# A change to a kernel

A Trainium2 kernel in Tile for eight cores. Each change is traced through the code before it is run; then its result is given, and at the end why.

## The inputs

From the reference program:

~~~python
D_MODEL = 1024
BATCH = 1
SEQ = 512
DEPTH = 1
CHUNK = 64
MIX_A_WIDTH = D_MODEL // 2
MIX_B_WIDTH = D_MODEL - MIX_A_WIDTH
A_GROUPS = 8
A_GROUP_DIM = MIX_A_WIDTH // A_GROUPS
A_BLOCK = 128
B_HEADS = 8
B_HEAD_DIM = MIX_B_WIDTH // B_HEADS
B_LEFT_CHUNKS = 8
B_BAND = (B_LEFT_CHUNKS + 1) * CHUNK
REL_CLIP = 128
PEER_HEADS = 8
PEER_NKEYS = 128
PEER_EXPERTS = PEER_NKEYS * PEER_NKEYS
PEER_QDIM = 256
PEER_HALF = PEER_QDIM // 2
PEER_TOPK = 16
PEER_TOKEN_BLOCK = 128
IN_COLS = 2 * MIX_A_WIDTH + 3 * MIX_B_WIDTH
EPS = 1e-6
NEG_INF = -1e30
kernel_name = "hybrid_gmlp_chunkattn_peer_block"
_drawn_inputs = setup_float32
def setup_float32(seed: int = 0) -> dict:
    key = jax.random.key(0)
    ks = jax.random.split(key, 16)
    f32 = jnp.float32
    nrm = lambda k, shape, sc: jax.random.normal(k, shape, f32) * sc
    return {
        "x": nrm(ks[0], (BATCH, SEQ, D_MODEL), 1.0),
        "ln_mix_g": 1.0 + nrm(ks[1], (DEPTH, D_MODEL), 0.02),
        "w_in": nrm(ks[2], (DEPTH, D_MODEL, IN_COLS), D_MODEL ** -0.5),
        "gmlp_norm_g": 1.0 + nrm(ks[3], (DEPTH, MIX_A_WIDTH), 0.02),
        "gmlp_w_s": nrm(ks[4], (DEPTH, A_GROUPS, A_BLOCK, A_BLOCK), A_BLOCK ** -0.5),
        "gmlp_b_s": 1.0 + nrm(ks[5], (DEPTH, A_GROUPS, A_BLOCK), 0.1),
        "q_norm_g": 1.0 + nrm(ks[6], (DEPTH, B_HEAD_DIM), 0.02),
        "k_norm_g": 1.0 + nrm(ks[7], (DEPTH, B_HEAD_DIM), 0.02),
        "rel_bias": nrm(ks[8], (DEPTH, B_HEADS, 2 * REL_CLIP + 1), 0.1),
        "w_out": nrm(ks[9], (DEPTH, D_MODEL, D_MODEL), D_MODEL ** -0.5),
        "ln_ffn_g": 1.0 + nrm(ks[10], (DEPTH, D_MODEL), 0.02),
        "peer_w_query": nrm(ks[11], (DEPTH, D_MODEL, PEER_HEADS * PEER_QDIM), D_MODEL ** -0.5),
        "peer_sub_keys": nrm(ks[12], (DEPTH, PEER_HEADS, 2, PEER_NKEYS, PEER_HALF), PEER_HALF ** -0.5),
        "peer_u": nrm(ks[13], (DEPTH, PEER_EXPERTS, D_MODEL), D_MODEL ** -0.5),
        "peer_v": nrm(ks[14], (DEPTH, PEER_EXPERTS, D_MODEL), 0.1),
    }
def setup_float32(seed=0):
    import zlib
    import numpy as np
    out = dict(_drawn_inputs(seed))
    spreads = {}
    factors = {'ln_mix_g': 3.742,
     'gmlp_norm_g': 23.152,
     'q_norm_g': 8.0,
     'k_norm_g': 8.0,
     'rel_bias': 23.138,
     'ln_ffn_g': 64.0,
     'gmlp_b_s': 3.573}
    for name, (base, spread) in spreads.items():
        noise = np.random.default_rng([zlib.crc32(name.encode()), seed]).standard_normal(out[name].shape)
        drawn = base * np.exp(spread * noise) if base else spread * noise
        out[name] = __import__('jax').numpy.asarray(drawn.astype(out[name].dtype))
    for name, factor in factors.items():
        out[name] = (out[name] * factor).astype(out[name].dtype)
    return out
def setup_inputs():
    return {k: jnp.asarray(v).astype(jnp.bfloat16) for k, v in setup_float32(0).items()}
~~~

## The kernel

This version passes the check below.

~~~python
import collections
import contextlib
import concourse.bass as bass
from concourse import mybir
F32 = mybir.dt.float32
BF = mybir.dt.bfloat16
FR = mybir.dt.float32r
FH = mybir.dt.float16
U32 = mybir.dt.uint32
I32 = mybir.dt.int32
AF = mybir.ActivationFunctionType
ALU = mybir.AluOpType
AX = mybir.AxisListType
ET = mybir.EngineType
GROUPS = [list(range(8))]
EPS = 1e-6
NT = 3
NEG = -1e30
STARTS = [0, 16, 24, 29, 33, 36, 38, 40] + list(range(42, 50))
COUNTS = [16, 8, 5, 4, 3, 2, 2, 2]
def input_shard_spec():
    c = ("core_a", "core_b", "hbm")
    return {
        "gmlp_norm_g": (None, c),
        "gmlp_w_s": (None, c, None, None),
        "gmlp_b_s": (None, c, None),
        "rel_bias": (None, c, None),
        "peer_w_query": (None, None, c),
        "peer_sub_keys": (None, c, None, None, None),
        "peer_u": (None, c, None),
        "peer_v": (None, c, None),
    }
def kernel(tc, ins, outs):
    with tc.manual_schedule(engines={ET.PE, ET.Activation, ET.DVE, ET.SP}):
        _body(tc, ins, outs)
def _body(tc, ins, outs):
    nc = tc.nc
    V, S, P, T, Y = nc.vector, nc.scalar, nc.gpsimd, nc.tensor, nc.sync
    def exchange(out, in_, stream, behind=(), **kw):
        block = nc.cur_bb.bb.instructions
        n = len(block)
        with tc.collective(replica_groups=GROUPS, shared_outs=[out], sems=1, stream=stream) as cc:
            (sem,) = cc.sems
            inc = cc.remote_dma_broadcast_einops(out, in_, remote_sem=sem, **kw)
            cc.wait_inc(sem, inc, acquire=[out])
        for first in behind:
            after(first, next(i for i in block[n:] if i.engine == ET.Pool), "ahead of the exchange on its engine")
        return block[-1]
    def inst(i):
        return i if isinstance(i, mybir.Instruction) else i.ins
    def after(first, then, reason):
        tc.add_manual_dep(inst(then), inst(first).name, mybir.DependencyInfo(mybir.DependencyClass.Sync, mybir.DependencyReason.DATA), reason=reason)
    with contextlib.ExitStack() as st:
        sb = st.enter_context(tc.tile_pool(name="sb", bufs=1))
        tk = st.enter_context(tc.tile_pool(name="tk", bufs=1))
        ps = st.enter_context(tc.tile_pool(name="ps", bufs=1, space=bass.MemoryType.PSUM))
        dr = st.enter_context(tc.tile_pool(name="dr", bufs=1, space=bass.MemoryType.DRAM))
        def psA(shape, dt, name):
            return ps.tile(shape, dt, name=name, tag="A", bufs=2)
        def psB(shape, dt, name):
            return ps.tile(shape, dt, name=name, tag="B", bufs=2)
        def psC(shape, dt, name):
            return ps.tile(shape, dt, name=name, tag="C", bufs=2)
        def psU(shape, dt, name):
            return ps.tile(shape, dt, name=name, tag="U", bufs=2)
        early = contextlib.ExitStack()
        er = early.enter_context(tc.tile_pool(name="early", bufs=1))
        first = contextlib.ExitStack()
        fr = first.enter_context(tc.tile_pool(name="first", bufs=1, side="right"))
        fill = collections.deque()
        def F(engines):
            for e in engines:
                if fill:
                    fill.popleft()(e)
        pid = S.partition_id()
        idb = sb.tile([128, 128], BF, name="idb")
        P.memset(idb[:], 1.0)
        P.affine_select(out=idb[:], in_=idb[:], pattern=[[-1, 128]], compare_op=ALU.is_equal, fill=0.0, base=0, channel_multiplier=1)
        flip = er.tile([128, 128], BF, name="flip")
        P.memset(flip[:], 1.0)
        P.affine_select(out=flip[:], in_=flip[:], pattern=[[1, 128]], compare_op=ALU.is_equal, fill=0.0, base=-127, channel_multiplier=1)
        vecs = sb.tile([32, 128], BF, name="vecs")
        V.memset(vecs[:], 0.0)
        x = [er.tile([128, 1024], BF, name="xin", tag="big", bufs=8) for _ in range(4)]
        def load_x(a):
            Y.dma_start(out=x[a][:], in_=ins["x"][0][128 * a:128 * a + 128, :])
        win = fr.tile([128, 8, 5, 64], BF, name="win")
        def load_w(eng, index, j):
            eng.dma_start(
                out=win[:, :, j, :],
                in_=ins["w_in"][0][:, bass.ds(index * 64 + 512 * j, 64)].rearrange("(k p) c -> p k c", p=128),
            )
        for j in (2, 3, 4):
            load_w(S, pid, j)
        rb = er.tile([1, 257], BF, name="rb")
        load_x(0)
        Y.dma_start(out=rb[:], in_=ins["rel_bias"][0])
        load_x(1)
        dum = sb.tile([1, 8], F32, name="dum")
        V.memset(dum[:], 0.0)
        S.activation(out=dum[:, 0:1], in_=dum[:, 1:2], func=AF.Gelu_apprx_tanh)
        pidy = Y.partition_id()
        load_w(Y, pidy, 0)
        load_w(Y, pidy, 1)
        ones = sb.tile([32, 128], F32, name="ones")
        V.memset(ones[:], 1.0)
        eps = sb.tile([128, 1], F32, name="eps")
        V.memset(eps[:], EPS)
        onesb = sb.tile([128, 128], BF, name="onesb")
        V.memset(onesb[:], 1.0)
        pw = sb.tile([128, 8], F32, name="pw")
        V.memset(pw[:], -0.5)
        idz = sb.tile([32, 32], BF, name="idz")
        V.tensor_copy(idz[:], idb[0:32, 0:32])
        cst = sb.tile([128, 2, 16], BF, name="cst")
        for j in range(16):
            V.memset(cst[:, 0, j:j + 1], float(STARTS[j]))
            V.memset(cst[:, 1, j:j + 1], float(STARTS[j] - (STARTS[j - 1] if j else 0)))
        sel = sb.tile([128, 3, 16], BF, name="sel")
        V.memset(sel[:], 0.0)
        with nc.allow_low_precision(reason="sum of one-hots"):
            V.tensor_reduce(out=sel[:, 1, :], in_=idb[:].rearrange("p (r t) -> p t r", t=16), axis=AX.X, op=ALU.add)
        erow = er.tile([1, 640], BF, name="erow")
        V.memset(erow[:, 639:640], 0.0)
        V.tensor_copy(erow[:, 0:383], rb[:, 256:257].to_broadcast([1, 383]))
        rev = bass.AP(rb[:].tensor, rb[:, 256:257].offset, [list(rb[:].ap[0]), [-1, 256]])
        V.tensor_copy(erow[:, 383:639], rev)
        escr = dr.tile([1, 640], BF, name="escr")
        Y.dma_start(out=escr[:], in_=erow[:])
        load_x(2)
        load_x(3)
        wsr = er.tile([128, 128], BF, name="wsr")
        Y.dma_start(out=wsr[:], in_=ins["gmlp_w_s"][0, 0])
        sk = er.tile([128, 2, 128], BF, name="sk")
        gvb = er.tile([128, 64], BF, name="gvb")
        Y.dma_start(out=gvb[:], in_=ins["gmlp_norm_g"][0].partition_broadcast(128))
        UT = sb.tile([128, 16, 8, 128], BF, name="UT")
        for i in range(NT):
            Y.dma_start_transpose(out=UT[:, i], in_=ins["peer_u"][0][128 * i:128 * i + 128, :])
            if i == 0:
                biasr = er.tile([128, 512], BF, name="biasr")
                eap = escr[:]
                bias_in = Y.dma_start(out=biasr[:], in_=bass.AP(eap.tensor, eap.offset, [[1, 128], [1, 512]]))
        P.dma_start(out=vecs[0:8, :], in_=ins["ln_mix_g"][0].rearrange("(k p) -> k p", p=128))
        P.dma_start(out=vecs[17:18, 0:64], in_=ins["q_norm_g"][0:1, :])
        P.dma_start(out=vecs[18:19, 0:64], in_=ins["k_norm_g"][0:1, :])
        P.dma_start(out=vecs[8:16, :], in_=ins["ln_ffn_g"][0].rearrange("(k p) -> k p", p=128))
        P.dma_start(out=vecs[16:17, :], in_=ins["gmlp_b_s"][0])
        idf = sb.tile([128, 128], F32, name="idf")
        P.tensor_copy(idf[:], idb[:])
        idr = sb.tile([128, 128], FR, name="idr")
        P.tensor_copy(idr[:], idf[:])
        warm = psA([128, 8, 128], BF, "warm")
        def dummy(n):
            for i in range(n):
                T.transpose(warm[:, i % 8, :], idb[:], idb[:])
        dummy(18)
        def warmup(n):
            w = psU([128, 8, 128], BF, "u_p")
            for i in range(n):
                T.transpose(w[:, i % 8, :], idb[:], idb[:])
        gcol = sb.tile([128, 32], F32, name="gcol")
        def rsqrt_mean(out, ss, n):
            V.tensor_scalar(out=out, in0=ss, scalar1=1.0 / n, scalar2=EPS, op0=ALU.mult, op1=ALU.add)
            return P.tensor_tensor(out=out, in0=out, in1=pw[0:out.shape[0], 0:out.free_size()], op=ALU.pow)
        wp = fr.tile([128, 8, 5, 64], FR, name="wp")
        for j in (2, 3, 4):
            P.tensor_copy(wp[:, :, j, :], win[:, :, j, :])
        def cast_w(j):
            S.activation(out=wp[:, :, j, :], in_=win[:, :, j, :], func=AF.Copy)
        ssx = er.tile([128, 4], F32, name="ssx")
        rx = er.tile([128, 4], F32, name="rx")
        junk = er.tile([128, 1024], BF, name="junk")
        uvg = er.tile([128, 4, 2, 64], F32, name="uvg")
        qkv = er.tile([128, 4, 3, 64], F32, name="qkv")
        va = er.tile([128, 4, 64], BF, name="va")
        ssv = [er.tile([128, 2], F32, name=f"ssv{h}") for h in range(2)]
        ssvr = [er.tile([128, 8, 2], F32, name=f"ssvr{h}") for h in range(2)]
        xT = [fr.tile([128, 8, 256], FR, name=f"xT{h}") for h in range(2)]
        xts = {}
        def transpose_x(a):
            xts[a] = psB([128, 8, 128], BF, "xt_p")
            for k in range(8):
                T.transpose(xts[a][:, k, :], x[a][:, 128 * k:128 * k + 128], idb[:])
        def evac_x(a, k0=0, k1=8):
            h, j = a // 2, a % 2
            V.tensor_tensor(out=xT[h][:, k0:k1, 128 * j:128 * j + 128], in0=xts[a][:, k0:k1, :], in1=gcol[:, k0:k1].unsqueeze(2).to_broadcast([128, k1 - k0, 128]), op=ALU.mult)
        def evac_x_act(a):
            h, j = a // 2, a % 2
            for k in range(8):
                S.activation(out=xT[h][:, k, 128 * j:128 * j + 128], in_=xts[a][:, k, :], func=AF.Copy, scale=gcol[:, k:k + 1])
        def square_x(a):
            S.activation(out=junk[:], in_=x[a][:], func=AF.Square, accum_out=ssx[:, a:a + 1])
        pps = {}
        def project_part(a, pool, name, j0, j1):
            h, j = a // 2, a % 2
            pp = pool([128, 512], F32, name)
            for k in range(8):
                T.matmul(pp[:, 0:64 * (j1 - j0)], lhsT=xT[h][:, k, 128 * j:128 * j + 128], rhs=wp[:, k, j0:j1, :].rearrange("p j c -> p (j c)"), start=(k == 0), stop=(k == 7))
            return pp
        def project_qkv(a):
            pps[a, 1] = project_part(a, psU, "qkv_p", 2, 5)[:, 0:192]
        def project_uv(a):
            pps[a, 0] = project_part(a, psA, "uv_p", 0, 2)[:, 0:128]
        def project(a):
            pp = project_part(a, psA, "proj_p", 0, 5)
            pps[a, 0], pps[a, 1] = pp[:, 0:128], pp[:, 128:320]
        def proj_act(a):
            h, j = a // 2, a % 2
            S.activation(out=uvg[:, a, :, :].rearrange("p j c -> p (j c)"), in_=pps[a, 0], func=AF.Gelu_apprx_tanh, scale=rx[:, a:a + 1])
            S.activation(out=junk[:, 0:64], in_=uvg[:, a, 1, :], func=AF.Square, accum_out=ssv[h][:, j:j + 1])
        def proj_dve(a):
            V.tensor_scalar(out=qkv[:, a, :, :].rearrange("p j c -> p (j c)"), in0=pps[a, 1], scalar1=rx[:, a:a + 1], scalar2=None, op0=ALU.mult)
        gqk = er.tile([64, 1], F32, name="gqk")
        gm1 = er.tile([128, 1], F32, name="gm1")
        gm2 = er.tile([1, 1], F32, name="gm2")
        wT = er.tile([128, 128], FR, name="wT")
        kyT = er.tile([128, 2, 128], FR, name="kyT")
        gmax = sb.tile([128, 1], F32, name="gmax")
        gsc = er.tile([128, 8], F32, name="gsc")
        ginv = er.tile([128, 1], F32, name="ginv")
        cps = {}
        def consts_a():
            gcol2_p = psC([128, 32], BF, "gcol2_p")
            T.transpose(gcol2_p[:], vecs[:], idb[0:32, 0:32])
            V.tensor_copy(gcol[:, 8:32], gcol2_p[:, 8:32])
            V.tensor_tensor(out=gqk[:], in0=gcol[0:64, 17:18], in1=gcol[0:64, 18:19], op=ALU.mult)
            V.tensor_reduce(out=gm1[:], in_=gcol[:, 8:16], axis=AX.X, op=ALU.max, apply_absolute_value=True)
        def consts_w():
            wt_p = psC([128, 128], BF, "wt_p")
            T.transpose(wt_p[:], wsr[:], idb[:])
            V.tensor_copy(wT[:], wt_p[:])
            V.memset(wT[64:128, 0:64].bitcast(F32), 0.0)
        def consts_b():
            gm_p = psC([1, 128], F32, "gm_p")
            T.transpose(gm_p[:], gm1[:], idf[:])
            V.tensor_reduce(out=gm2[:], in_=gm_p[:], axis=AX.X, op=ALU.max)
        def consts_d():
            sk_p = psC([128, 2, 128], BF, "sk_p")
            T.transpose(sk_p[:, 0, :], sk[:, 0, :], idb[:])
            T.transpose(sk_p[:, 1, :], sk[:, 1, :], idb[:])
            V.tensor_copy(kyT[:], sk_p[:])
        def consts_c():
            gmx_p = psC([128, 1], F32, "gmx_p")
            T.matmul(gmx_p[:], lhsT=ones[0:1, :], rhs=gm2[:], start=True, stop=True)
            V.tensor_scalar(out=gmax[:], in0=gmx_p[:], scalar1=1e-30, scalar2=None, op0=ALU.max)
            V.reciprocal(ginv[:], gmax[:])
            V.tensor_scalar(out=gsc[:], in0=gcol[:, 8:16], scalar1=ginv[:], scalar2=None, op0=ALU.mult)
        xo = []
        def load_small():
            Y.dma_start(out=sk[:], in_=ins["peer_sub_keys"][0, 0].rearrange("h k d -> k h d"))
            for h in range(2):
                xh = er.tile([32, 1024], BF, name=f"xo{h}")
                for j in range(2):
                    Y.dma_start(out=xh[16 * j:16 * j + 16, :], in_=ins["x"][0][bass.ds(pidy * 16 + 128 * (2 * h + j), 16), :])
                xo.append(xh)
        wo = er.tile([128, 8, 1024], BF, name="wo")
        wq = er.tile([128, 8, 256], BF, name="wq")
        def load_wo(pieces, then=None):
            for i, hf in pieces:
                d = Y.dma_start(
                    out=wo[64 * hf:64 * hf + 64, 4 * i:4 * i + 4, :],
                    in_=ins["w_out"][0][512 * hf + 256 * i:512 * hf + 256 * i + 256, :].rearrange("(r p) d -> p r d", p=64),
                )
                if then is not None:
                    after(then, d, "the exchange goes first")
        def load_wq(then):
            d = Y.dma_start(out=wq[:], in_=ins["peer_w_query"][0].rearrange("(k p) c -> p k c", p=128))
            after(then, d, "the exchange goes first")
        U = []
        def load_u(n, then=None):
            for _ in range(min(n, 16 - NT - len(U))):
                i = NT + len(U)
                ui = er.tile([128, 1024], BF, name="ui", tag="big", bufs=8)
                d = Y.dma_start(out=ui[:], in_=ins["peer_u"][0][128 * i:128 * i + 128, :])
                if then is not None:
                    after(then, d, "the exchange goes first")
                U.append(ui)
        def ut(i):
            def f(eng):
                u_p = psU([128, 8, 128], BF, "u_p")
                for k in range(8):
                    T.transpose(u_p[:, k, :], U[i - NT][:, 128 * k:128 * k + 128], idb[:])
                if eng == "v":
                    V.tensor_copy(UT[:, i], u_p[:])
                else:
                    S.activation(out=UT[:, i], in_=u_p[:], func=AF.Copy)
            return f
        for i in range(NT, 16):
            fill.append(ut(i))
        kT = er.tile([64, 512], FR, name="kT")
        rq, kn, qT, qkps = {}, {}, {}, {}
        pows = []
        kTs = []
        def norm_a(h):
            t0, t1 = 2 * h, 2 * h + 2
            sq = er.tile([128, 2, 2, 64], F32, name="sq", bufs=2)
            V.tensor_tensor(out=sq[:], in0=qkv[:, t0:t1, 0:2, :], in1=qkv[:, t0:t1, 0:2, :], op=ALU.mult)
            r = er.tile([128, 2, 2], F32, name="rqk", bufs=2)
            V.tensor_reduce(out=r[:].rearrange("p j a -> p a j"), in_=sq[:], axis=AX.X, op=ALU.add)
            V.tensor_scalar(out=r[:], in0=r[:], scalar1=1.0 / 64.0, scalar2=EPS, op0=ALU.mult, op1=ALU.add)
            for j in (1, 0):
                pows.append(P.tensor_tensor(out=r[:, j, :], in0=r[:, j, :], in1=pw[:, 0:2], op=ALU.pow))
            rq[h] = r
            qk_p = (psB if h else psC)([64, 2, 256], F32, "qk_p")
            for j in range(2):
                T.transpose(qk_p[:, 0, 128 * j:128 * j + 128], qkv[:, t0 + j, 0, :], idf[:])
            qkps[h] = qk_p
        def norm_q(h):
            q = er.tile([64, 256], FR, name="qT", bufs=2)
            V.tensor_scalar(out=q[:], in0=qkps[h][:, 0, :], scalar1=gqk[:], scalar2=0.125, op0=ALU.mult, op1=ALU.mult)
            qT[h] = q
        def norm_v(h):
            V.tensor_copy(va[:, 2 * h:2 * h + 2], qkv[:, 2 * h:2 * h + 2, 2, :])
        def norm_b(h):
            t0, t1 = 2 * h, 2 * h + 2
            kn[h] = kk = er.tile([128, 2, 64], F32, name="kn", bufs=2)
            V.tensor_tensor(out=kk[:], in0=qkv[:, t0:t1, 1, :], in1=rq[h][:, 1, :].unsqueeze(2).to_broadcast([128, 2, 64]), op=ALU.mult)
        def norm_c(h):
            kk = kn[h]
            for j in range(2):
                T.transpose(qkps[h][:, 1, 128 * j:128 * j + 128], kk[:, j, :], idf[:])
            kTs.append(S.activation(out=kT[:, 256 * h:256 * h + 256], in_=qkps[h][:, 1, :], func=AF.Copy))
        mix = [er.tile([128, 2, 128], F32, name=f"mix{h}") for h in range(2)]
        sps, prs, dens, maxes = {}, {}, {}, []
        def att_s(a):
            h, j = a // 2, a % 2
            n = 128 * (a + 1)
            s_p = psA([128, 512], F32, "s_p")
            T.matmul(s_p[:, 0:n], lhsT=qT[h][:, 128 * j:128 * j + 128], rhs=kT[:, 0:n], start=True, stop=True)
            sps[a] = s_p
        def att_max(a):
            h, j = a // 2, a % 2
            n = 128 * (a + 1)
            ss = er.tile([128, 512], F32, name="ss", bufs=2)
            V.scalar_tensor_tensor(out=ss[:, 0:n], in0=sps[a][:, 0:n], scalar=rq[h][:, 0, j:j + 1], in1=bias[:, 512 - n:512], op0=ALU.mult, op1=ALU.add)
            nmx = er.tile([128, 1], F32, name="nmx", bufs=2)
            den = er.tile([128, 1], F32, name="den", bufs=2)
            maxes.append(V.tensor_reduce(out=nmx[:], in_=ss[:, 0:n], axis=AX.X, op=ALU.max, negate=True))
            pr = er.tile([128, 512], BF, name="pr", bufs=2)
            S.activation(out=pr[:, 0:n], in_=ss[:, 0:n], func=AF.Exp, bias=nmx[:], accum_out=den[:])
            prs[a], dens[a] = pr, den
        def att_t(a):
            pT_p = (psB if h else psC)([128, 4, 128], BF, "pT_p")
            for i in range(a + 1):
                T.transpose(pT_p[:, i, :], prs[a][:, 128 * i:128 * i + 128], idb[:])
            pT = er.tile([128, 4, 128], BF, name="pT", bufs=2)
            V.tensor_copy(pT[:, 0:a + 1, :], pT_p[:, 0:a + 1, :])
            rden = er.tile([128, 1], F32, name="rden", bufs=2)
            V.reciprocal(rden[:], dens[a][:])
            prs[a], dens[a] = pT, rden
        def att_o(a):
            h, j = a // 2, a % 2
            o_p = psC([128, 64], F32, "o_p")
            for i in range(a + 1):
                T.matmul(o_p[:], lhsT=prs[a][:, i, :], rhs=va[:, i, :], start=(i == 0), stop=(i == a))
            V.tensor_scalar(out=mix[h][:, j, 64:128], in0=o_p[:], scalar1=dens[a][:], scalar2=None, op0=ALU.mult)
        rvs, vns, vgs = {}, {}, {}
        def gate_g(h):
            vg = er.tile([128, 2, 64], F32, name="vg", bufs=1)
            V.tensor_tensor(out=vg[:], in0=uvg[:, 2 * h:2 * h + 2, 1, :], in1=gvb[:].unsqueeze(1).to_broadcast([128, 2, 64]), op=ALU.mult)
            vgs[h] = vg
        def gate_a(h):
            rv = er.tile([128, 2], F32, name="rv", bufs=2)
            V.tensor_reduce(out=rv[:], in_=ssvr[h][:].rearrange("p r f -> p f r"), axis=AX.X, op=ALU.add)
            rsqrt_mean(rv[:], rv[:], 512.0)
            rvs[h] = rv
        def gate_b(h):
            vn = er.tile([128, 2, 64], FR, name="vn", bufs=2)
            V.tensor_tensor(out=vn[:], in0=vgs[h][:], in1=rvs[h][:].unsqueeze(2).to_broadcast([128, 2, 64]), op=ALU.mult)
            vns[h] = vn
        def gate_c(h):
            t0, t1 = 2 * h, 2 * h + 2
            vn = vns[h]
            sp_p = psC([128, 2, 64], F32, "sp_p")
            T.matmul(sp_p[:].rearrange("p a c -> p (a c)"), lhsT=wT[:], rhs=vn[:].rearrange("p a c -> p (a c)"), start=True, stop=True)
            V.scalar_tensor_tensor(out=mix[h][:, :, 0:64], in0=sp_p[:], scalar=gcol[:, 16:17], in1=uvg[:, t0:t1, 0, :], op0=ALU.add, op1=ALU.mult)
        mR = {}
        mixdone = []
        got_m = []
        def mix_t(h):
            m_p = (psB if h else psC)([128, 2, 128], F32, "m_p")
            for j in range(2):
                T.transpose(m_p[:, j, :], mix[h][:, j, :], idf[:])
            mT = er.tile([128, 8, 2, 2, 16], BF, name=f"mT{h}")
            m_v = m_p[:].rearrange("p a (s t) -> p s a t", t=16)
            V.tensor_copy(mT[:, :, 0], m_v)
            mixdone.append(V.tensor_tensor(out=mT[:, :, 1], in0=m_v, in1=mT[:, :, 0], op=ALU.subtract))
            m = er.tile([128, 8, 64], BF, name=f"mR{h}")
            got_m.append(exchange(m[:], mT[:].rearrange("p s h a t -> p s (h a t)"), "m", rearrange="R p S f -> S p R f", behind=(pows[1],)))
            mR[h] = m
        got_x = {}
        x1ps = {}
        x1n = {}
        x1T, xa, xgs, r1s, sqs = {}, {}, {}, {}, {}
        def x1_rest(h):
            x1_e(h)
            G(1)
            F("s")
            yield
            x1_b(h)
            yield
            F("s")
            G(1)
            x1_c(h)
            yield
        def x1_a(h):
            x1_p = psC([128, 8, 32], F32, "x1_p")
            for r in range(-1, 8):
                for k in range(8):
                    if r < 0:
                        T.matmul(x1_p[:, k, :], lhsT=xo[h][:, 128 * k:128 * k + 128], rhs=idz[:], start=(k == 0), stop=False)
                        continue
                    for part in range(2):
                        m = T.matmul(x1_p[:, k, :], lhsT=wo[:, r, 128 * k:128 * k + 128], rhs=mR[h][:, r, 32 * part:32 * part + 32], start=False, stop=(r == 7 and k == 7 and part == 1))
            x1ps[h] = x1_p
        def x1_e(h):
            x1_p = x1ps[h]
            sqx = er.tile([128, 8, 32], BF, name="sqx", bufs=2)
            S.activation(out=sqx[:], in_=x1_p[:], func=AF.Square)
            xg = er.tile([128, 8, 32], F32, name="xg", bufs=1)
            V.tensor_tensor(out=xg[:], in0=x1_p[:], in1=gsc[:].unsqueeze(2).to_broadcast([128, 8, 32]), op=ALU.mult)
            x1 = er.tile([128, 8, 32], FR, name=f"x1T{h}")
            S.activation(out=x1[:], in_=x1_p[:], func=AF.Copy)
            x1T[h] = x1
            xgs[h], sqs[h] = xg, sqx
        def x1_n(h):
            x1n[h] = sb.tile([32, 1024], F32, name=f"x1n{h}")
            for dh in range(2):
                n_p = psC([32, 512], F32, "n_p")
                for k in range(4):
                    T.matmul(n_p[:, 128 * k:128 * k + 128], lhsT=x1T[h][:, 4 * dh + k, :], rhs=idr[:], start=True, stop=True)
                S.activation(out=x1n[h][:, 512 * dh:512 * dh + 512], in_=n_p[:], func=AF.Copy)
        def x1_bc0():
            ss_p = psC([128, 32], F32, "ss_p")
            for k in range(8):
                T.matmul(ss_p[:], lhsT=onesb[:], rhs=sqs[0][:, k, :], start=(k == 0), stop=(k == 7))
            r1 = er.tile([128, 32], F32, name="r1b")
            S.activation(out=r1[:], in_=ss_p[:], func=AF.Sqrt, scale=1.0 / 1024.0, bias=eps[:])
            V.reciprocal(r1[:], r1[:])
            xb = er.tile([128, 8, 32], FH, name="xb0")
            xah = sb.tile([128, 8, 8, 32], FH, name="xa0")
            for i in range(2):
                k0, k1 = 4 * i, 4 * i + 4
                V.tensor_tensor(out=xb[:, k0:k1], in0=xgs[0][:, k0:k1], in1=r1[:].unsqueeze(1).to_broadcast([128, 4, 32]), op=ALU.mult)
                got_x[i] = exchange(xah[:, :, k0:k1, :].rearrange("p r k t -> p r (k t)"), xb[:, k0:k1].rearrange("p k t -> p (k t)"), "xX"[i], repeat="R p f -> S p R f", behind=(pows[1],))
            xa[0] = xah
        def x1_b(h):
            ssx_p = psC([32, 1], F32, "ssx_p")
            for k in range(8):
                T.matmul(ssx_p[:], lhsT=sqs[h][:, k, :], rhs=onesb[:, 0:1], start=(k == 0), stop=(k == 7))
            r1 = er.tile([32, 1], F32, name="r1", bufs=2)
            rsqrt_mean(r1[:], ssx_p[:], 1024.0)
            r1s[h] = r1
        def x1_c(h):
            dg = er.tile([32, 32], F32, name="dg", bufs=2)
            V.tensor_scalar(out=dg[:], in0=idf[0:32, 0:32], scalar1=r1s[h][:], scalar2=None, op0=ALU.mult)
            r1_p = psC([128, 32], F32, "r1_p")
            T.matmul(r1_p[:], lhsT=ones[:], rhs=dg[:], start=True, stop=True)
            xb = er.tile([128, 8, 32], FH, name=f"xb{h}")
            V.tensor_tensor(out=xb[:], in0=xgs[h][:], in1=r1_p[:].unsqueeze(1).to_broadcast([128, 8, 32]), op=ALU.mult)
            xah = sb.tile([128, 8, 8, 32], FH, name=f"xa{h}")
            exchange(xah[:].rearrange("p r k t -> p r (k t)"), xb[:].rearrange("p k t -> p (k t)"), "x", repeat="R p f -> S p R f", behind=(pows[1],))
            xa[h] = xah
        sc = {}
        qlast = []
        def query(h):
            qq_p = psA([128, 2, 256], F32, "qq_p")
            for k in range(8):
                for hf in range(2):
                    m = T.matmul(qq_p[:, hf, :], lhsT=wq[:, k, 128 * hf:128 * hf + 128], rhs=xa[h][:, :, k, :].rearrange("p r (a t) -> p a r t", a=2), start=(k == 0 and hf == 0), stop=(k == 7 and hf == 1))
            qq = er.tile([128, 2, 256], FR, name="qq", bufs=1)
            if h == 0:
                V.tensor_scalar(out=qq[:], in0=qq_p[:], scalar1=gmax[:], scalar2=None, op0=ALU.mult)
            else:
                S.activation(out=qq[:], in_=qq_p[:], func=AF.Copy, scale=gmax[:])
            return qq
        def scores(h, qq):
            sch = sb.tile([128, 2, 2, 128], F32, name=f"sc{h}")
            sc_p = psC([128, 2, 2, 128], F32, "sc_p")
            for j in range(2):
                for hf in range(2):
                    m = T.matmul(sc_p[:, j, hf, :], lhsT=qq[:, hf, 128 * j:128 * j + 128], rhs=kyT[:, hf, :], start=True, stop=True)
            S.activation(out=sch[:], in_=sc_p[:], func=AF.Copy)
            sc[h] = sch
            qlast.append(m)
        hT = [sb.tile([128, 16, 2, 128], BF, name=f"hT{h}") for h in range(2)]
        H = collections.deque()
        hp = [None]
        def h_unit(h, i):
            def f():
                if i % 2 == 0:
                    hp[0] = psA([128, 2, 256], F32, "h_p")
                for k in range(8):
                    T.matmul(hp[0][:, i % 2, :], lhsT=UT[:, i, k, :], rhs=xa[h][:, :, k, :].rearrange("p r (a t) -> p a r t", a=2), start=(k == 0), stop=(k == 7))
                if i % 2 == 1:
                    S.activation(out=hT[h][:, i - 1:i + 1].rearrange("p i a t -> p i (a t)"), in_=hp[0][:], func=AF.Gelu_apprx_tanh, scale=gmax[:])
            return f
        for h in range(2):
            for i in range(16):
                H.append((h, i, h_unit(h, i)))
        done_u = [16 - len(fill)]
        def G(n=1):
            for _ in range(min(n, len(H))):
                h, i, f = H.popleft()
                while fill and 16 - len(fill) <= i:
                    F("s")
                f()
        tks, sls = {}, {}
        def topk_a(h):
            v16 = tk.tile([128, 2, 2, 16], F32, name="v16", bufs=2)
            ix = tk.tile([128, 2, 16, 2], U32, name="ix", bufs=2)
            rows = [(a, hf) for a in range(2) for hf in range(2)]
            tmps = {}
            for step in range(5):
                for a, hf in rows:
                    row = sc[h][:, a, hf, :]
                    if step == 0:
                        V.max(v16[:, a, hf, 0:8], row)
                        yield
                    elif step == 1:
                        tmps[a, hf] = tk.tile([128, 128], F32, name="tmp", bufs=4)
                        V.match_replace(tmps[a, hf][:], v16[:, a, hf, 0:8], row, -3.0e38)
                        yield
                    elif step == 2:
                        V.max(v16[:, a, hf, 8:16], tmps[a, hf][:])
                        yield
                    elif step == 3:
                        V.max_index(ix[:, hf, 0:8, a], v16[:, a, hf, 0:8], row)
                        yield
                    else:
                        V.max_index(ix[:, hf, 8:16, a], v16[:, a, hf, 8:16], tmps[a, hf][:])
                        yield
            tks[h] = (v16, ix)
        def topk_b(h):
            v16, ix = tks[h]
            cand = tk.tile([128, 2, 50], F32, name="cand", bufs=2)
            for j, n in enumerate(COUNTS):
                V.tensor_tensor(out=cand[:, :, STARTS[j]:STARTS[j] + n], in0=v16[:, :, 1, 0:n], in1=v16[:, :, 0, j:j + 1].to_broadcast([128, 2, n]), op=ALU.add)
                yield
            V.tensor_tensor(out=cand[:, :, 42:50], in0=v16[:, :, 0, 8:16], in1=v16[:, :, 1, 0:1].to_broadcast([128, 2, 8]), op=ALU.add)
            yield
            best = tk.tile([128, 2, 16], F32, name="best", bufs=2)
            pos = tk.tile([128, 16, 2], U32, name="pos", bufs=2)
            tmp = tk.tile([128, 2, 50], F32, name="tmpc", bufs=2)
            for a in range(2):
                V.max(best[:, a, 0:8], cand[:, a, :])
                yield
            ixb = tk.tile([128, 2, 16, 2], BF, name="ixb", bufs=2)
            V.tensor_copy(ixb[:], ix[:])
            yield
            for a in range(2):
                V.match_replace(tmp[:, a, :], best[:, a, 0:8], cand[:, a, :], -3.0e38)
                yield
            di0 = tk.tile([128, 16, 2], BF, name="di0", bufs=2)
            V.tensor_copy(di0[:, 0:1, :], ixb[:, 0, 0:1, :])
            yield
            for a in range(2):
                V.max(best[:, a, 8:16], tmp[:, a, :])
                yield
            V.tensor_tensor(out=di0[:, 1:16, :], in0=ixb[:, 0, 1:16, :], in1=ixb[:, 0, 0:15, :], op=ALU.subtract)
            yield
            for a in range(2):
                V.max_index(pos[:, 0:8, a], best[:, a, 0:8], cand[:, a, :])
                yield
                V.max_index(pos[:, 8:16, a], best[:, a, 8:16], tmp[:, a, :])
                yield
            ee = tk.tile([128, 2, 16], F32, name="ee", bufs=2)
            V.tensor_tensor(out=ee[:], in0=best[:], in1=best[:, :, 0:1].to_broadcast([128, 2, 16]), op=ALU.subtract)
            yield
            tks[h] = (ixb, di0, pos, ee)
        def softmax_exp(h):
            ee = tks[h][3]
            S.activation(out=ee[:], in_=ee[:], func=AF.Tanh, scale=0.5)
        def topk_c(h):
            ixb, di0, pos, th = tks[h]
            ee = tk.tile([128, 2, 16], F32, name="ee2", bufs=2)
            V.tensor_scalar(out=ee[:], in0=th[:], scalar1=-1.0, scalar2=1.0, op0=ALU.mult, op1=ALU.add)
            yield
            V.reciprocal(ee[:], ee[:])
            yield
            V.scalar_tensor_tensor(out=ee[:], in0=th[:], scalar=1.0, in1=ee[:], op0=ALU.add, op1=ALU.mult)
            yield
            posb = tk.tile([128, 32], BF, name="posb", bufs=2)
            V.tensor_copy(posb[:], pos[:].rearrange("p k a -> p (k a)"))
            yield
            slot = tk.tile([128, 3, 2, 16], BF, name="slot", bufs=2)
            ge = tk.tile([128, 16, 32], BF, name="ge", bufs=1)
            V.tensor_tensor(out=ge[:], in0=posb[:].unsqueeze(1).to_broadcast([128, 16, 32]), in1=cs[:, 0], op=ALU.is_ge)
            yield
            m12 = tk.tile([128, 16, 2, 32], BF, name="m12", bufs=1)
            V.tensor_tensor(out=m12[:, :, 1, :], in0=ge[:], in1=cs[:, 1], op=ALU.mult)
            yield
            V.tensor_tensor(out=m12[:, :, 0, :].rearrange("p j (k a) -> p j k a", a=2), in0=ge[:].rearrange("p j (k a) -> p j k a", a=2), in1=di0[:].unsqueeze(2).to_broadcast([128, 16, 16, 2]), op=ALU.mult)
            yield
            for w in (8, 4, 2, 1):
                V.tensor_tensor(out=m12[:, 0:w], in0=m12[:, 0:w], in1=m12[:, w:2 * w], op=ALU.add)
                yield
            k2 = tk.tile([128, 32], BF, name="k2", bufs=2)
            V.tensor_tensor(out=k2[:], in0=posb[:], in1=m12[:, 0, 1], op=ALU.subtract)
            yield
            V.tensor_copy(slot[:, 0].rearrange("p a k -> p k a"), m12[:, 0, 0].rearrange("p (k a) -> p k a", a=2))
            yield
            m3 = tk.tile([128, 16, 32], BF, name="m3", bufs=1)
            m3v = m3[:].rearrange("p j (k a) -> p j k a", a=2)
            V.tensor_tensor(out=m3v, in0=k2[:].rearrange("p (k a) -> p k a", a=2).unsqueeze(1).to_broadcast([128, 16, 16, 2]), in1=iot[:, 0:16, 0:2].unsqueeze(2).to_broadcast([128, 16, 16, 2]), op=ALU.is_equal)
            yield
            es = tk.tile([128, 2], F32, name="es", bufs=2)
            V.tensor_reduce(out=es[:], in_=ee[:], axis=AX.X, op=ALU.add)
            yield
            V.tensor_tensor(out=m3v, in0=m3v, in1=ixb[:, 1].unsqueeze(2).to_broadcast([128, 16, 16, 2]), op=ALU.mult)
            yield
            V.reciprocal(es[:], es[:])
            yield
            for w in (8, 4, 2, 1):
                V.tensor_tensor(out=m3[:, 0:w], in0=m3[:, 0:w], in1=m3[:, w:2 * w], op=ALU.add)
                yield
                if w == 8:
                    V.tensor_tensor(out=slot[:, 2], in0=ee[:], in1=es[:].unsqueeze(2).to_broadcast([128, 2, 16]), op=ALU.mult)
                    yield
            V.tensor_copy(slot[:, 1].rearrange("p a k -> p k a"), m3[:, 0].rearrange("p (k a) -> p k a", a=2))
            yield
            sls[h] = slot
        srecv = {}
        def slots(h):
            slot = sls[h]
            ssend = tk.tile([16, 3, 8, 2, 16], BF, name="ssend", bufs=1)
            sp = psB([16, 3, 2, 128], BF, "slot_p")
            for q in range(3):
                for a in range(2):
                    T.transpose(sp[:, q, a, :], slot[:, q, a, :], idb[:])
            for q in range(3):
                V.tensor_copy(ssend[:, q], sp[:, q].rearrange("p a (s t) -> p s a t", t=16))
            sr = tk.tile([128, 3, 32], BF, name=f"srecv{h}")
            got_s = exchange(sr[:], ssend[:].rearrange("k q s a t -> k q (s a t)"), "s", rearrange="R k q (S t) -> S (R k) q t", behind=(mixdone[0],))
            srecv[h] = sr
            return got_s
        wrs, cr = {}, {}
        def w_prep(h):
            i1 = tk.tile([128, 32], I32, name="i1", bufs=2)
            V.tensor_copy(i1[:], srecv[h][:, 0, :])
            yield
            lo = tk.tile([128, 32], I32, name="lo", bufs=2)
            V.tensor_scalar(out=lo[:], in0=i1[:], scalar1=15, scalar2=None, op0=ALU.bitwise_and)
            yield
            hi = tk.tile([128, 32], I32, name="hi", bufs=2)
            V.tensor_scalar(out=hi[:], in0=i1[:], scalar1=4, scalar2=None, op0=ALU.logical_shift_right)
            yield
            lohi = tk.tile([128, 2, 32], BF, name="lohi", bufs=2)
            V.tensor_copy(lohi[:, 0], lo[:])
            yield
            V.tensor_copy(lohi[:, 1], hi[:])
            yield
            Rr = tk.tile([128, 16, 4, 8], BF, name="Rr", bufs=1)
            V.tensor_tensor(out=Rr[:], in0=lohi[:, 0].rearrange("p (g t) -> p g t", t=8).unsqueeze(1).to_broadcast([128, 16, 4, 8]), in1=iot[:, 0:16, :].unsqueeze(2).to_broadcast([128, 16, 4, 8]), op=ALU.is_equal)
            yield
            Cg = tk.tile([128, 8, 4, 8], BF, name="Cg", bufs=1)
            V.tensor_tensor(out=Cg[:], in0=lohi[:, 1].rearrange("p (g t) -> p g t", t=8).unsqueeze(1).to_broadcast([128, 8, 4, 8]), in1=iot[:, 0:8, :].unsqueeze(2).to_broadcast([128, 8, 4, 8]), op=ALU.is_equal)
            yield
            V.tensor_tensor(out=Cg[:], in0=Cg[:], in1=srecv[h][:, 2, :].rearrange("p (g t) -> p g t", t=8).unsqueeze(1).to_broadcast([128, 8, 4, 8]), op=ALU.mult)
            yield
            cr[h] = (Cg, Rr)
        ws_t = {}
        ab = {}
        def w_onehots(h, g):
            Cg, Rr = cr[h]
            A = lt.tile([128, 8, 16, 8], BF, name="A", bufs=3)
            Bm = lt.tile([128, 128, 8], BF, name="Bm", bufs=3)
            V.tensor_tensor(out=Bm[:], in0=srecv[h][:, 1, 8 * g:8 * g + 8].unsqueeze(1).to_broadcast([128, 128, 8]), in1=iot[:], op=ALU.is_equal)
            yield
            V.tensor_tensor(out=A[:], in0=Cg[:, :, g, :].unsqueeze(2).to_broadcast([128, 8, 16, 8]), in1=Rr[:, :, g, :].unsqueeze(1).to_broadcast([128, 8, 16, 8]), op=ALU.mult)
            ab[h, g] = (A, Bm)
            yield
        def w_mm(h, g):
            a = 2 * h + g // 2
            if g % 2 == 0:
                ws_t[a] = lt.tile([128, 8, 16, 16], BF, name="ws", bufs=2)
                wrs[a] = lt.tile([128, 8, 16, 16], BF, name="wr", bufs=4)
            A, Bm = ab[h, g]
            Av = A[:].rearrange("p c r t -> p (c r) t")
            for hh in range(2):
                w_p = psB([128, 4, 128], F32, "w_p")
                for t in range(4):
                    T.matmul(w_p[:, t, :], lhsT=Bm[:, :, 4 * hh + t], rhs=Av[:, :, 4 * hh + t], start=True, stop=True)
                o = 8 * (g % 2) + 4 * hh
                S.activation(out=ws_t[a][:].rearrange("p c i t -> p (c i) t")[:, :, o:o + 4], in_=w_p[:].rearrange("p t i -> p i t"), func=AF.Copy)
            if g % 2 == 1:
                exchange(wrs[a][:].rearrange("p c i t -> p c (i t)"), ws_t[a][:].rearrange("p c i t -> p c (i t)"), "w", rearrange="R p S f -> S p R f")
        def weight(a):
            h, j = a // 2, a % 2
            for i4 in range(4):
                hv = hT[h][:, 4 * i4:4 * i4 + 4, j, :].rearrange("p i (r t) -> p i r t", t=16)
                V.tensor_tensor(out=hv, in0=hv, in1=wrs[a][:, :, 4 * i4:4 * i4 + 4, :].rearrange("p r i t -> p i r t"), op=ALU.mult)
                yield
        def weave(*gens):
            gens = list(gens)
            while gens:
                for g in list(gens):
                    if next(g, None) is None and g.gi_frame is None:
                        gens.remove(g)
        def chain(*gens):
            for g in gens:
                yield from g
        def v_block(a, c, n):
            h, j = a // 2, a % 2
            y_p = psA([128, 512], F32, "y_p")
            for i in range(16):
                T.matmul(y_p[:, 0:n], lhsT=hT[h][:, i, j, :], rhs=VV[:, i, c:c + n], start=(i == 0), stop=(i == 15))
            ys = lt.tile([128, 512], BF, name="ys", bufs=2)
            S.activation(out=ys[:, 0:n], in_=y_p[:, 0:n], func=AF.Copy)
            yr = lt.tile([128, 512], BF, name="yr", bufs=2)
            exchange(yr[:, 0:n], ys[:, 0:n], "y", rearrange="R (S t) f -> S (R t) f")
            return yr
        def finish(a, c, n, yr):
            h, j = a // 2, a % 2
            o_p = psC([32, 512], F32, "fin_p")
            T.matmul(o_p[:, 0:n], lhsT=sel[:, 1 - j:3 - j, :].rearrange("p z t -> p (z t)"), rhs=yr[:, 0:n], start=True, stop=True)
            ob = lt.tile([32, 512], BF, name="ob", bufs=2)
            V.tensor_tensor(out=ob[:, 0:n], in0=o_p[:, 0:n], in1=x1n[h][:, c:c + n], op=ALU.add)
            of = lt.tile([128, 512], BF, name="of", bufs=2)
            exchange(of[:, 0:n], ob[16 * j:16 * j + 16, 0:n], "o", repeat="R p f -> S (R p) f")
            Y.dma_start(out=outs[0][0][128 * a:128 * a + 128, c:c + n], in_=of[:, 0:n])
        prev = []
        blocks = [(a, 512 * dh, 512) for a in range(4) for dh in range(2)][:-1] + [(3, 512, 256), (3, 768, 256)]
        def v_blocks(count):
            for _ in range(min(count, len(blocks))):
                a, c, n = blocks.pop(0)
                yr = v_block(a, c, n)
                if prev:
                    finish(*prev.pop())
                prev.append((a, c, n, yr))
        transpose_x(0)
        gcol_p = psC([128, 8], BF, "gcol_p")
        T.transpose(gcol_p[:], vecs[0:8, :], idb[0:8, 0:8])
        V.tensor_copy(gcol[:, 0:8], gcol_p[:])
        evac_x(0)
        transpose_x(1)
        evac_x(1)
        square_x(0)
        square_x(1)
        cast_w(0)
        cast_w(1)
        rsqrt_mean(rx[:, 0:2], ssx[:, 0:2], 1024.0)
        square_x(2)
        dummy(28)
        project_qkv(0)
        project_qkv(1)
        proj_dve(0)
        proj_dve(1)
        consts_a()
        project_uv(0)
        project_uv(1)
        norm_a(0)
        transpose_x(2)
        proj_act(0)
        bias_p = psU([128, 512], F32, "bias_p")
        T.matmul(bias_p[:], lhsT=flip[:], rhs=biasr[:], start=True, stop=True)
        proj_act(1)
        bias = er.tile([128, 512], BF, name="bias")
        S.activation(out=bias[:], in_=bias_p[:], func=AF.Copy)
        transpose_x(3)
        load_wo([(0, 0)])
        load_small()
        got_n = exchange(ssvr[0][:], ssv[0][:], "n", repeat="R p f -> S p R f", behind=(pows[1],))
        norm_q(0)
        norm_b(0)
        norm_c(0)
        S.activation(out=dum[:, 2:3], in_=uvg[0:1, 1, 0, 0:1], func=AF.Exp)
        consts_w()
        norm_v(0)
        warmup(6)
        V.memset(bias[0:64, 448:512], NEG)
        att_s(0)
        att_s(1)
        warmup(16)
        att_max(0)
        load_wo([(0, 1), (1, 0), (1, 1)], kTs[0])
        att_max(1)
        gate_g(0)
        gate_a(0)
        att_t(0)
        warmup(7)
        evac_x(2, 0, 4)
        att_t(1)
        gate_b(0)
        att_o(0)
        att_o(1)
        warmup(6)
        gate_c(0)
        mix_t(0)
        load_wq(mixdone[0])
        load_u(4, mixdone[0])
        evac_x(2, 4, 8)
        consts_b()
        warmup(12)
        consts_c()
        project(2)
        warmup(6)
        x1_a(0)
        square_x(3)
        evac_x_act(3)
        S.activation(out=dum[:, 2:3], in_=dum[:, 6:7], func=AF.Sqrt)
        rsqrt_mean(rx[:, 2:4], ssx[:, 2:4], 1024.0)
        x1_e(0)
        x1_bc0()
        project(3)
        first.close()
        vp = st.enter_context(tc.tile_pool(name="vp", bufs=1, side="right", reuse_waits="tile"))
        proj_act(2)
        proj_dve(2)
        F("v")
        consts_d()
        proj_dve(3)
        norm_a(1)
        proj_act(3)
        S.activation(out=dum[:, 3:4], in_=uvg[0:1, 3, 0, 0:1], func=AF.Exp)
        got_n = exchange(ssvr[1][:], ssv[1][:], "n", repeat="R p f -> S p R f", behind=(pows[3], mixdone[0]))
        F("s")
        x1_n(0)
        warmup(6)
        qq0 = query(0)
        G(1)
        scores(0, qq0)
        norm_b(1)
        norm_q(1)
        norm_v(1)
        norm_c(1)
        F("v")
        att_s(2)
        att_s(3)
        G(1)
        load_u(4, got_x[1])
        att_max(2)
        gate_g(1)
        gate_a(1)
        att_max(3)
        S.activation(out=dum[:, 4:5], in_=dens[3][0:1, :], func=AF.Gelu_apprx_tanh)
        F("s")
        gate_b(1)
        att_t(2)
        att_t(3)
        G(1)
        gate_c(1)
        att_o(2)
        att_o(3)
        F("s")
        mix_t(1)
        load_u(16, got_m[1])
        weave(topk_a(0))
        G(1)
        F("s")
        G(1)
        VV = vp.tile([128, 16, 1024], BF, name="VV")
        vd = []
        def load_v():
            for i in range(16):
                d = Y.dma_start(out=VV[:, i, :], in_=ins["peer_v"][0][128 * i:128 * i + 128, :])
                after(got_s if i < 3 else vd[i - 3], d, "the slots come first, then three loads in flight")
                vd.append(d)
        io_i = sb.tile([128, 128], I32, name="io_i")
        late = P.iota(io_i[:], pattern=[[1, 128]], base=0, channel_multiplier=0)
        after(mixdone[1], late, "off the first part's way")
        iot = sb.tile([128, 128, 8], BF, name="iot")
        P.tensor_copy(iot[:], io_i[:].unsqueeze(2).to_broadcast([128, 128, 8]))
        cs = sb.tile([128, 2, 16, 32], BF, name="cs")
        late = P.tensor_copy(cs[:], cst[:].unsqueeze(3).to_broadcast([128, 2, 16, 32]))
        after(mixdone[1], late, "off the first part's way")
        F("s")
        def topk_bc(h):
            yield from topk_b(h)
            softmax_exp(h)
            yield from topk_c(h)
        x1_a(1)
        rest = topk_bc(0)
        for _ in range(10):
            next(rest)
        weave(x1_rest(1), rest)
        F("s")
        G(1)
        F("s")
        G(1)
        qq1 = query(1)
        G(1)
        scores(1, qq1)
        F("s")
        got_s = slots(0)
        x1_n(1)
        F("sss")
        load_v()
        early.close()
        lt = st.enter_context(tc.tile_pool(name="late", bufs=1, reuse_waits="tile"))
        top = topk_a(1)
        for _ in range(4):
            next(top)
        weave(top, chain(w_prep(0), *[w_onehots(0, g) for g in range(4)]))
        G(5)
        for g in range(4):
            w_mm(0, g)
            G(1)
        weave(topk_b(1))
        softmax_exp(1)
        weave(topk_c(1), weight(0))
        G(9)
        slots(1)
        v_blocks(1)
        weave(w_prep(1))
        for g in range(4):
            weave(w_onehots(1, g))
            w_mm(1, g)
            G(2 if g % 2 else 1)
        weave(weight(1))
        G(len(H))
        v_blocks(1)
        weave(weight(2))
        v_blocks(2)
        weave(weight(3))
        v_blocks(len(blocks))
        finish(*prev.pop())
~~~

## The check

Each version is built for the chip and then run in the instruction-level simulator with its race detector on. The run must end, and the outputs must be finite and agree with the reference within bounds. A version can fail by a data race, a semaphore race, a deadlock, NaN or inf, wrong values, a read of memory that it has not written, or a refusal by the build. The simulator fills memory that was never written with NaN and refuses most reads of bytes that still belong to an earlier tile. Tile gives a tile its slot at its first write; tiles of one tag take their slots in the order in which the code first writes them, while other ready work may be reordered; a deadlock over slots is found when the kernel is built.

## Change 1, to the kernel above

~~~diff
--- before.py
+++ after.py
@@ -190,7 +190,7 @@
             for k in range(8):
                 S.activation(out=xT[h][:, k, 128 * j:128 * j + 128], in_=xts[a][:, k, :], func=AF.Copy, scale=gcol[:, k:k + 1])
         def square_x(a):
-            S.activation(out=junk[:], in_=x[a][:], func=AF.Square, accum_out=ssx[:, a:a + 1])
+            return S.activation(out=junk[:], in_=x[a][:], func=AF.Square, accum_out=ssx[:, a:a + 1])
         pps = {}
         def project_part(a, pool, name, j0, j1):
             h, j = a // 2, a % 2
@@ -291,7 +291,7 @@
         kT = er.tile([64, 512], FR, name="kT")
         rq, kn, qT, qkps = {}, {}, {}, {}
         pows = []
-        kTs = []
+        kTs, pTs = [], []
         def norm_a(h):
             t0, t1 = 2 * h, 2 * h + 2
             sq = er.tile([128, 2, 2, 64], F32, name="sq", bufs=2)
@@ -341,11 +341,11 @@
             S.activation(out=pr[:, 0:n], in_=ss[:, 0:n], func=AF.Exp, bias=nmx[:], accum_out=den[:])
             prs[a], dens[a] = pr, den
         def att_t(a):
-            pT_p = (psB if h else psC)([128, 4, 128], BF, "pT_p")
+            pT_p = (psB if a >= 2 else psU)([128, 4, 128], BF, "pT_p")
             for i in range(a + 1):
                 T.transpose(pT_p[:, i, :], prs[a][:, 128 * i:128 * i + 128], idb[:])
             pT = er.tile([128, 4, 128], BF, name="pT", bufs=2)
-            V.tensor_copy(pT[:, 0:a + 1, :], pT_p[:, 0:a + 1, :])
+            pTs.append(V.tensor_copy(pT[:, 0:a + 1, :], pT_p[:, 0:a + 1, :]))
             rden = er.tile([128, 1], F32, name="rden", bufs=2)
             V.reciprocal(rden[:], dens[a][:])
             prs[a], dens[a] = pT, rden
@@ -779,7 +779,6 @@
         gate_g(0)
         gate_a(0)
         att_t(0)
-        warmup(7)
         evac_x(2, 0, 4)
         att_t(1)
         gate_b(0)
@@ -792,7 +791,7 @@
         load_u(4, mixdone[0])
         evac_x(2, 4, 8)
         consts_b()
-        warmup(12)
+        warmup(18)
         consts_c()
         project(2)
         warmup(6)
~~~

### Trace

1. The hunks, in order.
 - `square_x` now returns its instruction. It writes no buffer beyond `junk` and `ssx`, as before.
 - `kTs, pTs = [], []` adds a Python list.
 - `att_t` chooses `psB if a >= 2 else psU` for `pT_p`, and appends the DVE copy to `pTs`. Tags B and U are touched, each with bufs=2.
 - `warmup(7)` after `att_t(0)` goes, which is one U tile fewer.
 - `warmup(12)` after `consts_b()` becomes `warmup(18)`.

2. Hunks 1 and 2: do the new names have uses that fail? The calls `square_x(0)` to `square_x(3)` drop the value. `pTs` is created before `att_t` is defined and is only appended to. No `after(...)` names it, so no dependency edge appears. Both are inert.

3. What did the old line select? `att_t` has no `h` of its own, so it took the one from `_body`. The loop `for h in range(2)` that fills `H` leaves it at 1, so all four `pT_p` were B tiles. After the change, a=2 and 3 keep B, while a=0 and 1 move to U.

4. Size and legality. `[128, 4, 128]` BF is 4*128*2 = 1024 bytes per partition, inside one 2 KiB bank. Tags A, B, C and U have two banks each, 8 in all, and no slot grows. The PE transpose writes bf16 in aligned pairs over 128 columns, and DVE reads PSUM in bf16, which the Trainium skill's PSUM page allows for any dtype.

5. U tiles by first write: 1 `qkv_p`(0), 2 `qkv_p`(1), 3 `bias_p`, 4 `warmup(6)`, 5 `warmup(16)`, 6 `pT_p`(0), 7 `pT_p`(1), 8 `warmup(6)` after `att_o(1)`, 9 `warmup(18)`, 10 `warmup(6)` after `project(2)`, 11 the `u_p` of `F("v")`. Each tile needs the release of the one two places earlier.

6. Can that order deadlock, taking PE and DVE strictly in code order?
 - Tile 3 needs `proj_dve(0)`, and tile 4 needs `proj_dve(1)`; both are earlier in the code.
 - Tile 5 needs the ACT copy into `bias`, also earlier and fed by tile 3 alone.
 - Tiles 6 and 7 need only the PE writes of 4 and 5.
 - Tile 8 needs the `pT` copy of a=0. On DVE that copy follows `gate_g(0)` and `gate_a(0)`, none of which waits for tile 8.
 - Tile 9 needs the copy of a=1, which `att_o(1)` already consumes earlier on PE.
 - Tile 10 needs PE's own tile 8, and tile 11 needs tile 9.
 No wait points forward.

7. `gate_a(0)` sits ahead of the copy on DVE and reads `ssvr[0]`, so does the exchange depend on the new tiles? It reads `ssv[0]`, written by `proj_act(0)` and `proj_act(1)`, and its `behind` edge is `pows[1]`. Both precede attention, so no loop arises.

8. B tiles now: `xt_p`(0) to `xt_p`(3), `qk_p`(1), `pT_p`(2), `pT_p`(3), `m_p`(1), `slot_p`. `qk_p`(1) needs `evac_x(2, 4, 8)`, and `pT_p`(2) needs `evac_x_act(3)`, both earlier. `pT_p`(3) needs `norm_q(1)` and `norm_c(1)`, earlier. `m_p`(1) needs the copy of a=2, consumed by `att_o(2)`. Formerly `pT_p`(0) stood behind `xt_p`(2), whose last reader comes after `mix_t(0)`. That wait is gone, so B is less tight.

9. Stale data or a bank conflict in U? For a=0 block 0 is written and `pT_p[:, 0:a + 1, :]` reads block 0; for a=1 blocks 0 and 1 are written and read. Leftover dummy transposes in blocks 2 and up are never read. Could tile 8's transposes hit the bank while DVE copies `pT_p`(0)? The slot release depends on that copy, so PE waits. Warm tile to `pT_p` is PE after PE with full 128-row operands, and the PSUM page says PE writes land in issue order. A 1- or 2-byte transpose overwrites whatever the bits are, so nothing accumulates.

10. Removing `warmup(7)` takes no reader and no semaphore with it; its neighbours on PE are the transposes of `att_t(0)` and `att_t(1)`. The second still waits for `prs[1]` from ACT's Exp. `warmup(18)` runs `w[:, i % 8, :]` for i=0 (block 0), i=9 (block 1) and i=17 (block 1), in bounds. It reads only `idb`, written at the start.

11. The `pT` SBUF tiles (bufs=2) are unchanged: a=2 reuses a=0's slot after `att_o(0)`.

12. Weighing: no fault found. The riskiest new access is `warmup(6)` writing the bank that held `pT_p`(0). It is closed by the `V.tensor_copy` into `pT`, which the slot release waits for and `att_o(0)` already needs. The forecast is a pass, with slight doubt over how the scheduler shifts the Pool work.

Verdict before the run: it passes the check (chance of passing: 92 in 100).

### Result

The version passed the check.

## Why change 1 passed

A near version deadlocked:

~~~text
concourse.bass_interp.DeadlockException: Deadlock detected!
Tile pT_p_482 (needed by I-483, InstMatmult from kernel.py::346) is waiting for a slot of tag 'B' of pool 'ps' (bufs=2); all of that tag's slots are held by xt_p_378, xt_p_395.
If the tiles on a line above must be live at the same time, raise bufs= for their tag or give some of them another tag.
Core 0, ins I-485, InstTensorCopy from kernel.py::348 deadlocked waiting for instruction I-483, InstMatmult from kernel.py::346 to complete in instruction I-485
Core 0, ins I-487, InstReciprocal from kernel.py::350 deadlocked waiting for instruction I-485, InstTensorCopy from kernel.py::348 to start in instruction I-487
[cut]
~~~

From that version to this one:

~~~diff
--- before.py
+++ after.py
@@ -342,5 +342,5 @@
             prs[a], dens[a] = pr, den
         def att_t(a):
-            pT_p = (psB if h else psU)([128, 4, 128], BF, "pT_p")
+            pT_p = (psB if a >= 2 else psU)([128, 4, 128], BF, "pT_p")
             for i in range(a + 1):
                 T.transpose(pT_p[:, i, :], prs[a][:, 128 * i:128 * i + 128], idb[:])
@@ -797,5 +797,5 @@
         warmup(6)
         x1_a(0)
-        after(pTs[1], square_x(3), "the attention goes first")
+        square_x(3)
         evac_x_act(3)
         S.activation(out=dum[:, 2:3], in_=dum[:, 6:7], func=AF.Sqrt)
~~~

The place most likely to break is the slot for `pT_p` at a=0 and a=1. `(psB if a >= 2 else psU)` draws both from U, whose earlier tiles are released by `proj_dve`, the `bias` copy or PE's own warm-up writes, so nothing later in the code is needed.

In the near version `h` is `_body`'s leftover 1, so every `pT_p` is a B tile. The message shows `pT_p_482` waiting while `xt_p_378` and `xt_p_395` hold both B slots; PE wrote four `xt_p` tiles into two slots before it, so these are x tiles 2 and 3. `evac_x(2, 4, 8)` stands on DVE behind the `pT` copies. `evac_x_act(3)` stands on ACT behind `square_x(3)`, which `after(pTs[1], square_x(3), ...)` held for the copy at a=1. That copy comes after a=0 has its slot, so the cycle closes: I-485 waits for I-483.

The kernel before the change also used B throughout. What protected it was an unheld `square_x(3)`: ACT could drain x tile 3 and free a slot.

The rule, from the message and the code: a tile waits until some slot of its tag is free, so at least one holder's release must not depend on that tile. This version breaks the cycle in both places; either edit alone is not run.

On a chip. No chip run of this version is shown, and a pass in the simulator leaves that open.

The trace in hindsight. The forecast was right. Steps 5 and 6 decided it: the early `pT_p` tiles are U tiles and no wait points forward.

Step 8 is false in "Formerly `pT_p`(0) stood behind `xt_p`(2)": that release follows the `pT` copy on DVE, so the passing kernel would have hung; the slot came from x tile 3, freed by `evac_x_act(3)`. Step 5's "Each tile needs the release of the one two places earlier" is therefore false as a rule; any free slot serves. The pairings in steps 6 and 8 that rest on it name a release that suffices, not one that is required. Step 8's list of B tiles ends at `slot_p`, yet `w_p` also uses `psB`.

The pass settles step 12's doubt over Pool scheduling for the simulator only.

To carry over. When a PSUM tile changes tag or a manual dependency is added near it, list the holders of that tag and check, per engine, that at least one release does not wait for the new tile's own readers. Check also which scope supplies a name such as `h` that selects the tag.
